# A change to a kernel

A Trainium2 kernel in raw Bass. Each change is traced through the code before it is run; then its result is given, and at the end why.

## The inputs

From the reference program:

~~~python
D_MODEL = 1024
BATCH = 1
SEQ = 256
DEPTH = 2
HEAD_DIM = 64
N_HEADS_SB = 8
N_HEADS_MOBA = 8
W_SB = N_HEADS_SB * HEAD_DIM
W_MOBA = N_HEADS_MOBA * HEAD_DIM
N_BRANCH = 2
IN_COLS = 3 * W_SB + 3 * W_MOBA + N_BRANCH * D_MODEL
SB_Q_BLOCK = 128
MOBA_BLOCK = 256
MOBA_TOPK = 3
MOBA_Q_CHUNK = 16
REL_BUCKETS = 32
REL_MAX_DIST = 128
D_FF = 3584
N_EXPERTS = 8
TOP_K = 2
D_FF_EXPERT = 3584
N_DENSE = (DEPTH + 1) // 2
N_MOE = DEPTH // 2
N_MOD = 6
EPS = 1e-6
NEG_INF = -1e30
kernel_name = 'hybrid_stickbreak_moba_moe_block'
_drawn_inputs = setup_inputs
def setup_inputs(seed: int = 0) -> dict:
    key = jax.random.key(seed)
    ks = jax.random.split(key, 20)
    f32 = jnp.float32
    def w(k, shape, fan_in, mult=1.0):
        return jax.random.normal(k, shape, f32) * (mult * fan_in ** -0.5)
    def gain(k, shape):
        return 1.0 + 0.05 * jax.random.normal(k, shape, f32)
    return {
        'x': jax.random.normal(ks[0], (BATCH, SEQ, D_MODEL), f32),
        'c': jax.random.normal(ks[1], (BATCH, D_MODEL), f32),
        'w_mod': w(ks[2], (DEPTH, D_MODEL, N_MOD * D_MODEL), D_MODEL, 0.5),
        'b_mod': 0.01 * jax.random.normal(ks[3], (DEPTH, N_MOD * D_MODEL), f32),
        'g_mix_pre': gain(ks[4], (DEPTH, D_MODEL)),
        'g_mix_post': gain(ks[5], (DEPTH, D_MODEL)),
        'g_ffn_pre': gain(ks[6], (DEPTH, D_MODEL)),
        'g_ffn_post': gain(ks[7], (DEPTH, D_MODEL)),
        'w_in': w(ks[8], (DEPTH, D_MODEL, IN_COLS), D_MODEL),
        'w_proj_sb': w(ks[9], (DEPTH, W_SB, D_MODEL), W_SB),
        'w_proj_moba': w(ks[10], (DEPTH, W_MOBA, D_MODEL), W_MOBA),
        'w_out': w(ks[11], (DEPTH, D_MODEL, D_MODEL), D_MODEL),
        'rel_bias': 0.5 * jax.random.normal(ks[12], (REL_BUCKETS, N_HEADS_MOBA), f32),
        'w1_dense': w(ks[13], (N_DENSE, D_MODEL, D_FF), D_MODEL),
        'w3_dense': w(ks[14], (N_DENSE, D_MODEL, D_FF), D_MODEL),
        'w2_dense': w(ks[15], (N_DENSE, D_FF, D_MODEL), D_FF),
        'w_router': w(ks[16], (N_MOE, D_MODEL, N_EXPERTS), D_MODEL),
        'w1_moe': w(ks[17], (N_MOE, N_EXPERTS, D_MODEL, D_FF_EXPERT), D_MODEL),
        'w3_moe': w(ks[18], (N_MOE, N_EXPERTS, D_MODEL, D_FF_EXPERT), D_MODEL),
        'w2_moe': w(ks[19], (N_MOE, N_EXPERTS, D_FF_EXPERT, D_MODEL), D_FF_EXPERT),
    }
def setup_inputs(seed=0):
    import zlib
    import numpy as np
    out = dict(_drawn_inputs(seed))
    spreads = {}
    factors = {}
    for name, (base, spread) in spreads.items():
        noise = np.random.default_rng([zlib.crc32(name.encode()), seed]).standard_normal(out[name].shape)
        drawn = base * np.exp(spread * noise) if base else spread * noise
        out[name] = __import__('jax').numpy.asarray(drawn.astype(out[name].dtype))
    for name, factor in factors.items():
        out[name] = (out[name] * factor).astype(out[name].dtype)
    return out
~~~

## The kernel

This version passes the check below. Parts that the changes do not touch are left out, as marked.

~~~python
from contextlib import ExitStack
import concourse.bass as bass
from concourse import mybir
F32 = mybir.dt.float32
F32R = mybir.dt.float32r
I32 = mybir.dt.int32
ALU = mybir.AluOpType
ACT = mybir.ActivationFunctionType
AX = mybir.AxisListType.X
P = 128
D = 1024
KC = D // P
S = 256
C = S // P
DH = 64
HEADS = 8
DEPTH = 2
NB = 512
UNIT = 2048
FF = 3584
FBLK = FF // NB
E = 8
EXTRA = 3
ITEMS = E + EXTRA
BUCKETS = 32
BLK = 10
MIX_UNITS = 28
FFN_UNITS = 6 * FBLK
RAW = 6
SPLIT = 3
LEAD = 2
MODS = 48
# ... lines 33 to 38 stand in the diff
MIX0 = 0
FFN0 = MIX0 + MIX_UNITS
MIX1 = FFN0 + FFN_UNITS
MOE0 = MIX1 + MIX_UNITS
FFN_BASE = [0, 2 * FBLK]
def build(nc, x_d, c_d, w_mod, b_mod, g_mix_pre, g_mix_post, g_ffn_pre, g_ffn_post, w_in, w_psb, w_pmo, w_out,
          rel_bias, w1_d, w3_d, w2_d, w_router, w1_m, w3_m, w2_m, onehot_d, dist_scratch, out_d):
    with ExitStack() as ctx:
        def sb(name, shape, dt=F32):
            return ctx.enter_context(nc.sbuf_tensor(name, shape, dt))
        def sem(name):
            return ctx.enter_context(nc.semaphore(name))
        raw = sb("raw", [P, RAW, UNIT])
        whi = sb("whi", [P, SPLIT, UNIT], F32R)
        wlo = sb("wlo", [P, SPLIT, UNIT], F32R)
        mraw = sb("mraw", [P, MRAW, KC, P])
        macc = sb("macc", [P, 2, P])
        x = sb("x", [P, C, D])
        hhi = sb("hhi", [P, KC, S], F32R)
        hlo = sb("hlo", [P, KC, S], F32R)
        ohi = sb("ohi", [P, KC, S], F32R)
        olo = sb("olo", [P, KC, S], F32R)
        wide = sb("wide", [P, 2 * C * D])
        gates = wide[:].rearrange("p (c n) -> p c n", c=C)
        xn = wide[:, 0:C * D].rearrange("p (c n) -> p c n", c=C)
        yacc = wide[:, C * D:2 * C * D].rearrange("p (c n) -> p c n", c=C)
        vals = sb("vals", [P, 2, C, NB])
        h32 = vals[:].rearrange("p b c n -> p (b c n)").rearrange("p (k t) -> p k t", k=KC)
        gat = vals[:, 1, 0, 0:S].rearrange("p (c s) -> p c s", c=C)
        gatT = vals[:, 1, 0, S:2 * S]
        h32e = vals[:, 0, :, :].rearrange("p c n -> p (c n)").rearrange("p (k t) -> p k t", k=KC)
        qk = sb("qk", [P, 4 * 4 * S])
        qkT = qk[:].rearrange("p (b c t) -> p b c t", b=4, c=4)
        merged = qk[:, 0:C * D].rearrange("p (c n) -> p c n", c=C)
        mtmp = qk[:, 2048:3072].rearrange("p (c n) -> p c n", c=C)
        hid = qk[:, 0:C * NB].rearrange("p (c n) -> p c n", c=C)
        silu = qk[:, C * NB:2 * C * NB].rearrange("p (c n) -> p c n", c=C)
        ysb = qk[:, 2048:3072]
        gdiag = qk[:, 3072:4096]
        bias = sb("bias", [P, HEADS, S])
        gate = sb("gate", [P, D])
        eb = sb("eb", [P, 2, 384])
        at = sb("at", [P, 2, 384])
        ident = sb("ident", [P, P])
# ... lines 83 to 86 left out
        modT = sb("modT", [P, DEPTH * MODS])
        colsB = sb("colsB", [P, 72])
        colsM = sb("colsM", [P, DEPTH * MODS])
# ... lines 90 to 105 left out
        rowsM = qk[0:DEPTH * MODS, 2048:2048 + P]
# ... lines 107 to 116 left out
        mraw_full = [sem(f"mraw_full{i}") for i in range(MRAW)]
# ... lines 118 to 123 left out
        mod_evac = sem("mod_evac")
# ... lines 125 to 228 left out
        def mod_product(dve, m, ms):
            dve.wait_ge(mraw_full[ms], 16 * ((m - MOD_FIRST) // MRAW + 1) if isinstance(m, int)
                        else m * (16 // MRAW) + (16 - (MOD_FIRST + ms) * (16 // MRAW)))
# ... lines 232 to 234 left out
        def mod_sum(pool, m, ms):
            pool.wait_ge(mod_prod, m - (MOD_FIRST - 1))
            nc.gpsimd.tensor_tensor(mraw[:, ms, 0:4, :], mraw[:, ms, 0:4, :], mraw[:, ms, 4:8, :], ALU.add)\
                .then_inc(mod_link, 1)
            pool.wait_ge(mod_link, m * 2 - (2 * MOD_FIRST - 1))
            nc.gpsimd.tensor_tensor(mraw[:, ms, 0:2, :], mraw[:, ms, 0:2, :], mraw[:, ms, 2:4, :], ALU.add)\
                .then_inc(mod_link, 1)
            pool.wait_ge(mod_link, m * 2 - (2 * MOD_FIRST - 2))
            wait_at_least(pool, mod_col, m - (MOD_FIRST + 1))
            nc.gpsimd.tensor_tensor(macc[:, ms, :], mraw[:, ms, 0, :], mraw[:, ms, 1, :], ALU.add)\
                .then_inc(mod_acc, 1)
        def mod_column(pe, m, ms):
            pe.wait_ge(mod_acc, m - (MOD_FIRST - 1))
            out = MODB[:, m:m + 1] if isinstance(m, int) else MODB[:, bass.ds(m, 1)]
            nc.tensor.matmul(out, macc[:, ms, :], ones[:, 0:1], start=True, stop=True).then_inc(mod_col, 1)
        def mod_take(dve, first, end, col_count):
            wait_at_least(dve, mod_col, col_count)
            nc.vector.tensor_copy(modT[:, first:end], MODB[:, first:end]).then_inc(mod_evac, 1)
        def mods_of_step(phase, u):
            if phase == 0:
                first = 16 + (2 * u if u < 4 else 4 + u)
                return list(range(first, first + (2 if u < 4 else 1)))
            return [90 + u] if u < 6 else []
# ... lines 258 to 265 left out
        def _(sp):
# ... lines 267 to 286 left out
                n = src.shape[-1]
                sp.dma_start(raw[:, slot(s), :].rearrange("p (k n) -> p k n", n=n), src)\
                    .then_inc(raw_full[slot(s)], 16)
            def load_mod(m, ms, l, col):
                wait_at_least(sp, mod_acc, m - (MOD_FIRST + MRAW - 1))
                cols = slice(col * P, col * P + P) if isinstance(col, int) else bass.ds(col * P, P)
                sp.dma_start(mraw[:, ms, :, :], w_mod[l].rearrange("(k p) n -> p k n", p=P)[:, :, cols])\
                    .then_inc(mraw_full[ms], 16)
            def ffn_unit(ws, b, j):
                if j < 4:
                    return load_up(ws[j // 2], j % 2, b)
                return load_down(ws[2], j - 4, b - 1)
            sp.dma_start(rowsM, b_mod.rearrange("l (m p) -> (l m) p", p=P)).then_inc(small_in, 16)
            for i, g in enumerate([g_mix_pre, g_mix_post, g_ffn_pre, g_ffn_post]):
                sp.dma_start(rowsB[16 * i:16 * i + 16, :], g.rearrange("l (m p) -> (l m) p", p=P))\
                    .then_inc(small_in, 16)
            sp.dma_start(rowsB[64:72, :], c_d.rearrange("b (m p) -> (b m) p", p=P)).then_inc(small_in, 16)
            sp.dma_start(x[:], x_d.rearrange("b (c p) n -> p (b c) n", p=P)).then_inc(x_in, 16)
            sp.dma_start(onehot, onehot_d).then_inc(rel_in, 16)
            sp.wait_ge(relx_set, 1)
            sp.dma_start(relx[0:BUCKETS, :], rel_bias).then_inc(rel_in, 16)
            sp.dma_start(wr[:], w_router[0].rearrange("(k p) e -> p k e", p=P)).then_inc(small_in, 16)
            for i in range(MOD_UNITS):
                cb, kh = divmod(i, 2)
                if i >= RAW:
                    sp.wait_ge(mod_unit, i - RAW + 1)
                sp.dma_start(raw[:, i % RAW, :].rearrange("p (k n) -> p k n", n=NB),
                             w_mod[0, kh * 512:(kh + 1) * 512, cb * NB:(cb + 1) * NB]
                             .rearrange("(k p) n -> p k n", p=P)).then_inc(raw_full[i % RAW], 16)
                if i == 3:
                    sp.wait_ge(dist_sb, 1)
                    sp.dma_start(dist_scratch[:, 0:DIST], distb[:, 0:DIST]).then_inc(dist_out, 16)
                    sp.wait_ge(dist_out, 16)
                    sp.dma_start(hank, bass.AP(dist_scratch.tensor, 0, [[1, P], [384, HEADS], [1, S]]))\
                        .then_inc(hank_in, 16)
            def phase_unit(n):
                if n < FFN0:
                    return load_mix(0, n)
                if n < MIX1:
                    u = n - FFN0
                    return ffn_unit(dense, 0, u) if u < 4 else ffn_unit(dense, FBLK, u - FFN_UNITS + 6)
                return load_mix(1, n - MIX1)
            dense = (w1_d[0], w3_d[0], w2_d[0])
            for s in range(LEAD):
# ... lines 331 to 361 stand in the diff
                for j in range(4):
                    load(MOE0 + j, item * FBLK, ffn_unit(ws, 0, j))
                with sp.Fori(0, FBLK - 1) as t:
                    for j in range(6):
                        load(MOE0 + 4 + j, item * FBLK + t, ffn_unit(ws, t + 1, j))
                for j in range(2):
                    load(MOE0 + FFN_UNITS - 2 + j, item * FBLK, load_down(ws[2], j, FBLK - 1))
            with sp.Fori(0, E) as e:
                load_expert(e, e)
            sp.wait_ge(ctl_done, 1)
            over = sp.value_load(ctli[0:1, 1:2], min_val=0, max_val=EXTRA)
            with sp.If(over > 0):
                with sp.Fori(0, over) as i:
                    e = sp.value_load(ctli[0:1, bass.ds(i + 2, 1)], min_val=0, max_val=E - 1)
                    load_expert(e, i + E)
            items = over + E
            for j in range(LEAD):
                load(MOE0 + j, items * FBLK, load_mix(0, j))
            for j in range(LEAD):
                sp.wait_ge(raw_full[slot(MOE0 + j)], dma_value(MOE0 + j, items * FBLK))
            sp.wait_ge(x_done, 4 * 4)
            sp.dma_start(out_d.rearrange("b (c p) n -> p (b c) n", p=P), x[:]).then_inc(x_out, 16)
            sp.wait_ge(x_out, 16)
        @block.scalar
        def _(act):
            def squares_of_x(q):
                for c in range(C):
                    if q:
                        act.wait_ge(x_done, 4 * (q - 1) + 2 * c + 2)
                        act.wait_ge(rstd_done, C * q)
                        act.wait_ge(xT_done, 4 * q)
                        act.wait_ge(ysq_done, squares[0])
                    elif c == 0:
                        act.wait_ge(x_in, 16)
                    scr = h32[:].rearrange("p k t -> p (k t)")[:, c * D:(c + 1) * D]
                    nc.scalar.activation(scr, x[:, c, :], ACT.Square, accum_out=ss[:, c:c + 1]).then_inc(sq_done, 1)
            def norm(q):
                if q:
                    squares_of_x(q)
                act.wait_ge(xT_done, 4 * q + 2)
                act.wait_ge(ab_done, q + 1)
                act.wait_ge(sq_done, C * (q + 1))
                for k in range(KC):
                    src = bank[k // 4][:, (k % 4) * P:(k % 4 + 1) * P]
                    nc.scalar.activation(h32[:, k, 0:P], src, ACT.Identity, scale=A[:, k:k + 1],
                                         bias=modT[:, SH[q] + k:SH[q] + k + 1]).then_inc(h32a, 1)
                if q < 3:
                    act.wait_ge(h32a, KC * (q + 1))
                    nc.scalar.activation(hhi[:, :, 0:P], h32[:, :, 0:P], ACT.Copy).then_inc(hhi_done, 1)
                    act.wait_ge(h32b, KC * (q + 1))
                    nc.scalar.activation(hhi[:, :, P:S], h32[:, :, P:S], ACT.Copy).then_inc(hhi_done, 1)
# ... lines 413 to 518 left out
            norm(0)
# ... lines 520 to 523 left out
            norm(1)
# ... lines 525 to 543 left out
            norm(2)
            mixer(1)
            out_squares(2)
            norm(3)
# ... lines 548 to 586 left out
        def _(dve):
# ... lines 588 to 597 left out
            def norm(q):
                link(nc.vector.tensor_tensor(modT[:, SH[q]:SH[q] + 16], modT[:, SH[q]:SH[q] + 16],
                                             colsM[:, SH[q]:SH[q] + 16], ALU.add))
                nc.vector.scalar_tensor_tensor(A[:], modT[:, SC[q]:SC[q] + KC], 1.0,
                                               colsB[:, G_PRE[q]:G_PRE[q] + KC], ALU.add, ALU.mult)\
                    .then_inc(ab_done, 1)
                if q:
                    normed(q)
                dve.wait_ge(xT_done, 4 * q + 4)
                dve.wait_ge(sq_done, C * (q + 1))
                dve.wait_ge(ab_done, q + 1)
                for k in range(KC):
                    src = bank[2 + k // 4][:, (k % 4) * P:(k % 4 + 1) * P]
                    nc.vector.tensor_scalar(h32[:, k, P:S], src, A[:, k:k + 1], modT[:, SH[q] + k:SH[q] + k + 1],
                                            ALU.mult, ALU.add).then_inc(h32b, 1)
                if q < 3:
                    for c in range(C):
                        dve.wait_ge(hhi_done, C * q + c + 1)
                        if c:
                            dve.wait_ge(h32b, KC * (q + 1))
                        nc.vector.tensor_tensor(hlo[:, :, c * P:(c + 1) * P], h32[:, :, c * P:(c + 1) * P],
                                                hhi[:, :, c * P:(c + 1) * P].bitcast(F32), ALU.subtract)\
                            .then_inc(hlo_done, 1)
# ... lines 621 to 652 left out
            def mixer(l):
# ... lines 654 to 659 left out
                        dve.wait_ge(z_done, n + 1)
                        if p < 4:
                            nc.vector.tensor_scalar(at[:, s, :], z[:, 0:384], 0.0, None, ALU.max).then_inc(z_relu, 1)
                            dve.wait_ge(z_relu, 8 * l + 2 * p + s + 1)
                            nc.vector.scalar_tensor_tensor(eb[:, s, :], at[:, s, :], -2.0, z[:, 0:384], ALU.mult,
                                                           ALU.add).then_inc(z_abs, 1)
                        else:
                            h = 2 * (p - 4) + s
                            links[0] += 2
                            nc.vector.tensor_tensor(eb[:, s, 0:S], z[:, 0:S], bias[:, h, :], ALU.add)\
                                .then_inc(dve_link, 1)
                            nc.vector.tensor_tensor(eb[:, s, S:384], z[:, S:384], bias[:, h, P:S], ALU.add)\
                                .then_inc(dve_link, 1)
                            dve.wait_ge(dve_link, links[0])
                            nc.vector.tensor_reduce(nmx[:, 2 * s:2 * s + 1], eb[:, s, 0:S], AX, ALU.max, negate=True)\
                                .then_inc(mo_max, 1)
                            nc.vector.tensor_reduce(nmx[:, 2 * s + 1:2 * s + 2], eb[:, s, S:384], AX, ALU.max,
                                                    negate=True).then_inc(mo_max, 1)
                    for s in range(2):
                        if p < 4:
                            nsb = 8 * l + 2 * p + s
                            dve.wait_ge(sb_ln, 4 * l + p + 1)
                            dve.wait_ge(z_relu, nsb + 1)
                            nc.vector.scalar_tensor_tensor(at[:, s, :], eb[:, s, :], -1.0, at[:, s, :], ALU.mult,
                                                           ALU.subtract).then_inc(sb_sum, 1)
                        else:
                            nmo = 8 * l + 2 * (p - 4) + s
                            dve.wait_ge(mo_exp, 2 * (nmo + 1))
                            link(nc.vector.reciprocal(rs[:, 2 * s:2 * s + 2], rs[:, 2 * s:2 * s + 2]))
                            nc.vector.tensor_scalar(eb[:, s, 0:S], eb[:, s, 0:S], rs[:, 2 * s:2 * s + 1], None,
                                                    ALU.mult).then_inc(mo_p, 1)
                            nc.vector.tensor_scalar(eb[:, s, S:384], eb[:, s, S:384], rs[:, 2 * s + 1:2 * s + 2],
                                                    None, ALU.mult).then_inc(mo_p, 1)
                def after_pv(p):
                    dve.wait_ge(ohi_done, 8 * l + p + 1)
                    nc.vector.tensor_tensor(olo[:, p, :], bank[6][:, 0:S], ohi[:, p, :].bitcast(F32), ALU.subtract)\
                        .then_inc(olo_done, 1)
                for u in range(MIX_UNITS):
                    split_lo(dve, base + u + LEAD)
                    if 7 <= u < 23 and (u - 7) % 2 == 0:
                        after_pv((u - 7) // 2)
                    if 5 <= u < 21 and (u - 5) % 2 == 0:
                        after_scores((u - 5) // 2)
# ... lines 703 to 709 stand in the diff
                        half = u - 20
                        dve.wait_ge(sig_done, C * (l + 1))
                        for c in range(C):
                            dve.wait_ge(unit_used, base + u + 1)
                            nc.vector.tensor_tensor(merged[:, c, half * NB:(half + 1) * NB], bank[2 * half + c][:],
                                                    gates[:, c, half * NB:(half + 1) * NB], ALU.mult)\
                                .then_inc(mg_evac, 1)
                    if 22 <= u < 24:
                        half = u - 22
                        for c in range(C):
                            dve.wait_ge(unit_used, base + u + 1)
                            link(nc.vector.tensor_tensor(mtmp[:, c, :], bank[(4 if half == 0 else 0) + c][:],
                                                         gates[:, c, D + half * NB:D + (half + 1) * NB], ALU.mult))
                            dve.wait_ge(mg_evac, 8 * l + 2 * half + c + 1)
                            cols = slice(half * NB, (half + 1) * NB)
                            nc.vector.tensor_tensor(merged[:, c, cols], merged[:, c, cols], mtmp[:, c, :], ALU.add)\
                                .then_inc(mg_evac, 1)
                    if u == 23:
                        for i in range(4):
                            half, c = divmod(i, 2)
                            dve.wait_ge(mhi_done, 4 * l + i + 1)
                            nc.vector.tensor_tensor(hlo[:, 4 * half:4 * half + 4, c * P:(c + 1) * P],
                                                    bank[[2, 3, 6, 4][i]][:].rearrange("p (k t) -> p k t", k=4),
                                                    hhi[:, 4 * half:4 * half + 4, c * P:(c + 1) * P].bitcast(F32),
                                                    ALU.subtract).then_inc(mlo_done, 1)
                        gate_diag(q)
                    if u == 25:
                        gate_take(q)
            def ffn_g(n, t, units):
                for c in range(n):
                    dve.wait_ge(unit_used, units)
                    dve.wait_ge(silu_done, t * n + (base_of[n] + c + 1))
                    wait_at_least(dve, gT_done, t * n + base_of[n])
                    nc.vector.tensor_tensor(hid[:, c, :], silu[:, c, :], bank[(2 if n == 2 else 1) + c][:], ALU.mult)\
                        .then_inc(g_done, 1)
            def ffn_glo(n, t, c):
                dve.wait_ge(gh_done, t * n + (base_of[n] + c + 1))
                nc.vector.tensor_tensor(olo[:, 0:4, c * P:(c + 1) * P], bank[6][:].rearrange("p (k t) -> p k t", k=4),
                                        ohi[:, 0:4, c * P:(c + 1) * P].bitcast(F32), ALU.subtract)\
                    .then_inc(gl_done, 1)
            def dense_add(t, c, units):
                if True:
                    for half in range(2):
                        k = 2 * c + half
                        if k < 3:
                            dve.wait_ge(yp_done, t * 3 + (k + 1))
                        else:
                            dve.wait_ge(unit_used, units)
                        dve.wait_ge(yadd_done, t * 4 + 1)
                        cols = slice(half * NB, (half + 1) * NB)
                        nc.vector.tensor_tensor(yacc[:, c, cols], yacc[:, c, cols], bank[4 + half][:], ALU.add)\
                            .then_inc(yadd_done, 1)
            base_of = {2: FFN_BASE[0], 1: FFN_BASE[1]}
            nc.vector.memset(ones[:], 1.0).then_inc(const, 1)
            nc.vector.memset(posI[:], -1.0).then_inc(const, 1)
            nc.vector.memset(wI[:], 0.0).then_inc(const, 1)
            dve.wait_ge(cols_ps, 2)
            nc.vector.tensor_copy(colsM[:], bank[4][:, 0:DEPTH * MODS]).then_inc(cols_sb, 1)
            nc.vector.tensor_copy(colsB[:], bank[4][:, P:P + 72]).then_inc(cols_sb, 1)
            dve.wait_ge(dist_ps, 1)
            nc.vector.tensor_copy(distb[:, 0:DIST], bank[5][0:HEADS, 0:DIST]).then_inc(dist_sb, 1)
            dve.wait_ge(cond_done, 1)
            normed(0)
            for i in range(4):
                dve.wait_ge(flip_ps, i + 1)
                nc.vector.tensor_copy(bias[:, 2 * i:2 * i + 2, :].rearrange("p h j -> p (h j)"), bank[4 + i % 2][:])\
                    .then_inc(bias_sb, 1)
            dve.wait_ge(mod_first, 1)
            mod_take(dve, 0, MOD_FIRST, 0)
            dve.wait_ge(mod_evac, 1)
            norm(0)
            for s in range(LEAD):
# ... lines 782 to 790 stand in the diff
                split_lo(dve, FFN0 + j + LEAD)
                mod_product(dve, MODS + j, j % MRAW)
                if j == 3:
                    gate_take(1)
                    ffn_g(2, 0, FFN0 + 4)
            with dve.Fori(0, FBLK - 1) as t:
                for j in range(6):
                    split_lo(dve, FFN0 + 4 + j + LEAD, t)
                    if j == 1:
                        ffn_glo(2, t, 0)
                    if j == 2:
                        ffn_glo(2, t, 1)
                    mod_product(dve, t * 6 + (MODS + 4 + j), j % MRAW)
                    if j == 3:
                        ffn_g(2, t + 1, t * 6 + (FFN0 + 8))
                    if j == 4:
                        dense_add(t, 0, None)
                dense_add(t, 1, t * 6 + (FFN0 + 10))
            for c in range(C):
                ffn_glo(2, FBLK - 1, c)
            for j in range(2):
                split_lo(dve, MIX1 + j)
                m = MODS + 4 + 6 * (FBLK - 1) + j
                mod_product(dve, m, m % MRAW)
                dense_add(FBLK - 1, j, MIX1)
            mod_take(dve, MODS, 90, 90 - MOD_FIRST)
            dve.wait_ge(mod_evac, 4)
            residual(1)
            norm(2)
            mixer(1)
            residual(2)
            norm(3)
            gate_diag(3)
            lg, cand, oh1, oh2, t5, pos, comb, mem = (rt[:, i, :, :] for i in range(8))
            m1, m2, i1, w1, w2 = (rt[:, 10, :, i:i + 1] for i in range(5))
            dlt = rt[:, 8, :, 0:1]
            ex = rt[:, 9, :, 0:1]
            cnt = rt[:, 11, 0, :]
            def wide8(v):
                return v.broadcast_to([P, C, E])
            iota8 = iota[:, 0:E].rearrange("p (a e) -> p a e", a=1).broadcast_to([P, C, E])
            def first_of_largest(values, top, onehot_out):
                link(nc.vector.tensor_reduce(top, values, AX, ALU.max))
                link(nc.vector.tensor_tensor(cand, values, wide8(top), ALU.is_lt))
# ... lines 835 to 922 left out
        def _(pool):
# ... lines 924 to 952 left out
            def norm(q):
                for c in range(C):
                    if q:
                        pool.wait_ge(xn_done, C * q)
                    inv_rms(rstd_done, sq_done, C * q + c + 1, c, 1, c, None)
# ... lines 958 to 968 left out
            def mixer(l):
                for u in range(MIX_UNITS):
# ... lines 971 to 979 left out
                    for m in mods_of_step(l, u):
                        mod_sum(pool, m, m % MRAW)
# ... lines 982 to 1009 left out
            norm(0)
            mixer(0)
            after(0, 0)
            norm(1)
            for j in range(4):
                mod_sum(pool, MODS + j, j % MRAW)
            with pool.Fori(0, FBLK - 1) as t:
                for j in range(6):
                    mod_sum(pool, t * 6 + (MODS + 4 + j), j % MRAW)
            for j in range(2):
                mod_sum(pool, 88 + j, j % MRAW)
            after(1, 4)
            norm(2)
            mixer(1)
            after(2, 6)
            norm(3)
# ... lines 1026 to 1028 left out
        def _(pe):
            def three(out, a_hi, a_lo, b_hi, b_lo, first, last, check=True):
                kw = {} if check else {"skip_group_check": True}
                nc.tensor.matmul(out, a_hi, b_hi, start=first, stop=False, **kw)
# ... lines 1033 to 1056 left out
            def mixer(l):
                base = MIX1 if l else MIX0
                def rows_step(s, a_hi, a_lo, kcs, banks, first, last):
                    w_hi, w_lo = unit(s, NB)
                    for c in range(C):
                        cs = slice(c * P, (c + 1) * P)
                        for k in range(4):
                            ins = three(bank[banks[c]][:], a_hi[:, kcs + k, cs], a_lo[:, kcs + k, cs], w_hi[:, k, :],
                                        w_lo[:, k, :], first and k == 0, last and k == 3)
# ... lines 1066 to 1108 left out
                for u in range(MIX_UNITS):
# ... lines 1110 to 1119 left out
                            w_hi, w_lo = unit(s, NB)
                            for cc in range(4):
                                out = bank[2 * (j % 2) + cc // 2][:, (cc % 2) * S:(cc % 2 + 1) * S]
                                cols = slice(cc * P, (cc + 1) * P)
                                for k in range(4):
                                    kk = 4 * kh + k
                                    ins = three(out, w_hi[:, k, cols], w_lo[:, k, cols], hhi[:, kk, :], hlo[:, kk, :],
                                                kh == 0 and k == 0 and cc % 2 == 0, kh == 1 and k == 3, check=False)
                        else:
                            b2 = 2 * (j % 2)
                            ins = rows_step(s, hhi, hlo, 4 * kh, (b2, b2 + 1), kh == 0, kh == 1)
                        ins.then_inc(unit_used, 1)
                    elif u < 24:
                        half = u % 2
                        branch = (u - 20) // 2
                        if u == 20:
                            pe.wait_ge(blk_evac, 2 * BLK * (l + 1))
                            pe.wait_ge(olo_done, 8 * l + 4)
                        if u == 22:
                            pe.wait_ge(olo_done, 8 * l + 8)
                        if u == 23:
                            pe.wait_ge(mg_evac, 8 * l + 2)
                        banks = [(0, 1), (2, 3), (4, 5), (0, 1)][u - 20]
                        rows_step(s, ohi, olo, 4 * branch, banks, True, True).then_inc(unit_used, 1)
                    else:
                        half, kh = divmod(u - 24, 2)
                        if u == 24:
                            pe.wait_ge(mlo_done, 4 * l + 2)
                            pe.wait_ge(mg_evac, 8 * (l + 1))
                        if u == 25:
                            pe.wait_ge(mlo_done, 4 * l + 4)
                        banks = [(0, 1), (2, 3)][half]
                        rows_step(s, hhi, hlo, 4 * kh, banks, kh == 0, kh == 1).then_inc(unit_used, 1)
                    if 7 <= u < 23 and (u - 7) % 2 == 0:
                        weighted((u - 7) // 2)
                    if 6 <= u < 22 and (u - 6) % 2 == 0:
                        arguments((u - 6) // 2)
                    if 5 <= u < 21 and (u - 5) % 2 == 0:
                        if u == 5:
                            pe.wait_ge(blk_evac, 2 * (BLK * l + 2))
                        if u == 7:
                            pass
                        if u == 13:
                            pe.wait_ge(blk_evac, 2 * (BLK * l + 5))
# ... lines 1164 to 1175 stand in the diff
                            pe.wait_ge(mg_evac, 8 * l + 4 + 2 * half + c + 1)
                            for k in range(4):
                                kk = 4 * half + k
                                ins = nc.tensor.transpose(bank[[2, 3, 6, 4][i]][:, k * P:(k + 1) * P],
                                                          merged[:, c, kk * P:(kk + 1) * P], ident[:])
# ... lines 1181 to 1186 stand in the diff
                for c in range(n):
                    cs = slice(c * P, (c + 1) * P)
                    for k in range(4):
                        ins = three(bank[banks + c][:], hhi[:, 4 * kh + k, cs], hlo[:, 4 * kh + k, cs], w_hi[:, k, :],
                                    w_lo[:, k, :], kh == 0 and k == 0, kh == 1 and k == 3)
                ins.then_inc(unit_used, 1)
            def hidden_T(n, t, c):
                pe.wait_ge(g_done, t * n + (base_of[n] + c + 1))
                wait_at_least(pe, gl_done, t * n + (base_of[n] + c))
                for k in range(4):
                    ins = nc.tensor.transpose(bank[6][:, k * P:(k + 1) * P], hid[:, c, k * P:(k + 1) * P], ident[:])
                ins.then_inc(gT_done, 1)
            def dense_down(t, s, r):
                pe.wait_ge(gl_done, t * 2 + 2)
                use(s + 1, r)
                for c in range(C):
                    cs = slice(c * P, (c + 1) * P)
                    for half in range(2):
                        if c:
                            pe.wait_ge(yadd_done, t * 4 + (half + 1) + 1)
                        else:
                            pe.wait_ge(yadd_done, t * 4 + 1)
                        for k in range(4):
                            w_hi, w_lo = unit(s + k // 2, D)
                            cols = slice(half * NB, (half + 1) * NB)
                            ins = three(bank[4 + half][:], ohi[:, k, cs], olo[:, k, cs], w_hi[:, k % 2, cols],
                                        w_lo[:, k % 2, cols], k == 0, k == 3)
                            if k % 2 and c and half:
                                ins.then_inc(unit_used, 1)
                        if not (c and half):
                            ins.then_inc(yp_done, 1)
            def expert_down(t, s, r, part, last=False):
                use(s, r)
                w_hi, w_lo = unit(s, D)
                for k in range(2):
                    kk = 2 * part + k
                    for half in range(2):
                        cols = slice(half * NB, (half + 1) * NB)
                        ins = three(bank[4 + half][:], ohi[:, kk, 0:P], olo[:, kk, 0:P], w_hi[:, k, cols],
                                    w_lo[:, k, cols], False, last and k == 1, check=False)
                ins.then_inc(unit_used, 1)
            base_of = {2: FFN_BASE[0], 1: FFN_BASE[1]}
            pe.wait_ge(const, 8)
            pe.wait_ge(small_in, 16 * 7)
            nc.tensor.transpose(bank[4][:, 0:DEPTH * MODS], rowsM, ident[0:DEPTH * MODS, 0:DEPTH * MODS])\
                .then_inc(cols_ps, 1)
            nc.tensor.transpose(bank[4][:, P:P + 72], rowsB, ident[0:72, 0:72]).then_inc(cols_ps, 1)
            pe.wait_ge(rel_in, 32)
            nc.tensor.matmul(bank[5][0:HEADS, 0:DIST], relx, onehot, start=True, stop=True).then_inc(dist_ps, 1)
            transposes(0)
            pe.wait_ge(cond_done, 1)
            for i in range(MOD_UNITS):
                cb, kh = divmod(i, 2)
                pe.wait_ge(raw_full[i % RAW], 16 * (i // RAW + 1))
                if cb >= 2 and kh == 0:
                    pe.wait_ge(mod_row, cb - 1)
                for k in range(4):
                    ins = nc.tensor.matmul(bank[6 + cb % 2][0:1, :], cond[:, 4 * kh + k:4 * kh + k + 1],
                                           raw[:, i % RAW, k * NB:(k + 1) * NB], start=kh == 0 and k == 0,
                                           stop=kh == 1 and k == 3)
                ins.then_inc(mod_unit, 1)
                if i in (5, 7):
                    pe.wait_ge(hank_in, 16)
                    pe.wait_ge(cols_sb, 2)
                    pe.wait_ge(dist_sb, 1)
                    if i == 7:
                        pe.wait_ge(bias_sb, 2)
                    for t in range(2):
                        h = 2 * (t + (i - 5))
                        nc.tensor.matmul(bank[4 + t][:], flip, hank[:, h:h + 2, :].rearrange("p h j -> p (h j)"),
                                         start=True, stop=True).then_inc(flip_ps, 1)
            for m in range(MOD_FIRST):
                if m == 0:
                    pe.wait_ge(mod_row, 4)
                ins = nc.tensor.matmul(MODB[:, m:m + 1], modrow[:, m * P:(m + 1) * P], ones[0:1, 0:1], start=True,
                                       stop=True)
            ins.then_inc(mod_first, 1)
            mixer(0)
            transposes(1)
            pe.wait_ge(hlo_done, C * 2)
            for j in range(4):
# ... lines 1268 to 1276 stand in the diff
                    if j == 0:
                        pe.wait_ge(silu_done, t * 2 + 2)
                    if j == 2:
                        pe.wait_ge(g_done, t * 2 + 2)
                    if j < 4:
                        up(2, FFN0 + 4 + j, t, j % 2, 2 * (j // 2))
                    if j == 1:
                        hidden_T(2, t, 0)
                    if j == 2:
# ... lines 1286 to 1296 stand in the diff
            transposes(3)
            pe.wait_ge(h32a, KC * 4)
            pe.wait_ge(h32b, KC * 4)
            pe.wait_ge(gate_sb, 6)
            for c in range(C):
                for k in range(KC):
                    ins = nc.tensor.matmul(bank[4][:, c * E:(c + 1) * E], h32[:, k, c * P:(c + 1) * P], wr[:, k, :],
                                           start=k == 0, stop=k == KC - 1)
            ins.then_inc(lg_done, 1)
            pe.wait_ge(mem_done, 1)
            mem = rt[:, 7, :, :]
            b5 = bank[5]
            nc.tensor.matmul(b5[:, 0:E], upper[:], mem[:, 0, :], start=True, stop=True)
            nc.tensor.matmul(b5[:, E:2 * E], ones[:], mem[:, 0, :], start=True, stop=False)
            nc.tensor.matmul(b5[:, E:2 * E], upper[:], mem[:, 1, :], start=False, stop=True)
            nc.tensor.matmul(b5[:, 2 * E:3 * E], ones[:], mem[:, 0, :], start=True, stop=False)
            nc.tensor.matmul(b5[:, 2 * E:3 * E], ones[:], mem[:, 1, :], start=False, stop=True).then_inc(pos_done, 1)
            def gather(item):
                pe.wait_ge(gat_done, item * 2 + 2)
                for half in range(2):
                    for k in range(4):
                        kk = 4 * half + k
                        for c in range(C):
                            ins = nc.tensor.matmul(bank[2 + half][:, k * P:(k + 1) * P], xn[:, c, kk * P:(kk + 1) * P],
                                                   gat[:, c, :], start=c == 0, stop=c == C - 1)
                    ins.then_inc(gath_done, 1)
            def slots_T(item):
                for c in range(C):
                    ins = nc.tensor.transpose(bank[7][:, c * P:(c + 1) * P], gat[:, c, :], ident[:])
                ins.then_inc(gatT_ps, 1)
            gather(0)
            slots_T(0)
            pe.wait_ge(cnt_sb, 1)
            gate_rows(3)
            nc.tensor.matmul(bank[6][0:1, 0:1], ones[:, 0:1], ones[:, 0:1], start=True, stop=True).then_inc(comb_ps, 1)
            def expert(i):
                pe.wait_ge(elo_done, i + 1)
                pe.wait_ge(gatT_sb, i + 1)
                for j in range(4):
                    if j == 0:
                        pe.wait_ge(silu_done, i * FBLK + base_of[1])
                    if j == 2:
                        pe.wait_ge(g_done, i * FBLK + base_of[1])
                    up(1, MOE0 + j, i * FBLK, j % 2, j // 2)
# ... lines 1341 to 1410 left out
~~~

## The check

Each version is built for the chip and then run in the instruction-level simulator with its race detector on. The run must end, and the outputs must be finite and agree with the reference within bounds. A version can fail by a data race, a semaphore race, a deadlock, NaN or inf, wrong values, a read of memory that it has not written, or a refusal by the build. The simulator fills memory that was never written with NaN and refuses most reads of bytes that still belong to an earlier tile.

## Change 1, to the kernel above

~~~diff
--- before.py
+++ after.py
@@ -33,6 +33,7 @@
 MOD_FIRST = 16
 MOD_UNITS = 8
 MRAW = 2
+MOD_LAG = 4
 EPS = 1e-6
 NEG = -1e30
 DIST = S + P - 1
@@ -331,31 +332,34 @@
                 load(s, 0, phase_unit(s))
             for u in range(MIX_UNITS):
                 load(u + LEAD, 0, phase_unit(u + LEAD))
-                for m in mods_of_step(0, u):
-                    load_mod(m, m % MRAW, 0, m)
+                if u >= MOD_LAG:
+                    for m in mods_of_step(0, u - MOD_LAG):
+                        load_mod(m, m % MRAW, 0, m)
             for j in range(4):
                 s = FFN0 + j + LEAD
                 load(s, 0, ffn_unit(dense, 0, j + LEAD) if j + LEAD < 4 else ffn_unit(dense, 1, j + LEAD - 4))
-                load_mod(MODS + j, j % MRAW, 1, j)
+                m = MODS + j - MOD_LAG
+                load_mod(m, m % MRAW, 0, m)
             with sp.Fori(0, FBLK - 2) as t:
                 for j in range(6):
                     jj = j + LEAD
                     src = ffn_unit(dense, t + 1, jj) if jj < 6 else ffn_unit(dense, t + 2, jj - 6)
                     load(FFN0 + 4 + jj, t, src)
-                    load_mod(t * 6 + (MODS + 4 + j), j % MRAW, 1, t * 6 + (4 + j))
+                    load_mod(t * 6 + (MODS + 4 + j - MOD_LAG), j % MRAW, 1, t * 6 + (4 + j - MOD_LAG))
             for j in range(6):
                 jj = j + LEAD
                 src = ffn_unit(dense, FBLK - 1, jj) if jj < 6 else ffn_unit(dense, FBLK, jj - 2)
                 load(FFN0 + 4 + jj + 6 * (FBLK - 2), 0, src)
-                m = MODS + 4 + 6 * (FBLK - 2) + j
+                m = MODS + 4 + 6 * (FBLK - 2) + j - MOD_LAG
                 load_mod(m, m % MRAW, 1, m - MODS)
             for j in range(2):
                 load(MIX1 + j, 0, load_mix(1, j))
-                m = MODS + 4 + 6 * (FBLK - 1) + j
+                m = MODS + 4 + 6 * (FBLK - 1) + j - MOD_LAG
                 load_mod(m, m % MRAW, 1, m - MODS)
             for u in range(MIX_UNITS - LEAD):
                 load(MIX1 + u + LEAD, 0, load_mix(1, u + LEAD))
-                for m in mods_of_step(1, u):
+                m = 90 + u - MOD_LAG
+                if m < DEPTH * MODS:
                     load_mod(m, m % MRAW, 1, m - MODS)
             def load_expert(e, item):
                 ws = (w1_m[0, e], w3_m[0, e], w2_m[0, e])
@@ -703,7 +707,7 @@
                     for m in mods_of_step(l, u):
                         mod_product(dve, m, m % MRAW)
                     if u == 22:
-                        first, end = [(MOD_FIRST, 43), (90, 96)][l]
+                        first, end = [(MOD_FIRST, 42), (90, 96)][l]
                         mod_take(dve, first, end, end - MOD_FIRST)
                         dve.wait_ge(mod_evac, [2, 5][l])
                     if 20 <= u < 22:
@@ -782,9 +786,9 @@
                 split_lo(dve, s)
             mixer(0)
             residual(0)
-            mod_take(dve, 43, MODS, MODS - MOD_FIRST)
+            norm(1)
+            mod_take(dve, 42, MODS, MODS - MOD_FIRST)
             dve.wait_ge(mod_evac, 3)
-            norm(1)
             gate_diag(1)
             nc.vector.memset(yacc[:], 0.0).then_inc(yadd_done, 1)
             for j in range(4):
@@ -1164,12 +1168,13 @@
                         scores((u - 5) // 2)
                     if u in (6, 14):
                         pe.wait_ge(blk_evac, 2 * (BLK * l + (3 if u == 6 else 6)))
-                    for m in mods_of_step(l, u):
-                        if l == 0 and u in (0, 23):
-                            pe.wait_ge(mod_evac, 1 if u == 0 else 2)
-                        if l == 1 and u == 0:
-                            pe.wait_ge(mod_evac, 4)
-                        mod_column(pe, m, m % MRAW)
+                    if l == 0 and u in (1, 23):
+                        pe.wait_ge(mod_evac, 1 if u == 1 else 2)
+                    if l == 1 and u == 1:
+                        pe.wait_ge(mod_evac, 4)
+                    if u:
+                        for m in mods_of_step(l, u - 1):
+                            mod_column(pe, m, m % MRAW)
                     if u == 23:
                         for i in range(4):
                             half, c = divmod(i, 2)
@@ -1181,6 +1186,8 @@
                             ins.then_inc(mT_done, 1)
                     if u == 25:
                         gate_rows(2 * l)
+                if l == 0:
+                    mod_column(pe, MODS - 1, 1)
             def up(n, s, r, kh, banks):
                 use(s, r)
                 w_hi, w_lo = unit(s, NB)
@@ -1268,9 +1275,10 @@
                 up(2, FFN0 + j, 0, j % 2, 2 * (j // 2))
                 if j == 2:
                     gate_rows(1)
-                if j == 0:
+                if j == 1:
                     pe.wait_ge(mod_evac, 3)
-                mod_column(pe, MODS + j, j % MRAW)
+                if j:
+                    mod_column(pe, MODS + j - 1, (j - 1) % MRAW)
             pe.wait_ge(gate_sb, 4)
             with pe.Fori(0, FBLK - 1) as t:
                 for j in range(6):
@@ -1286,11 +1294,11 @@
                         hidden_T(2, t, 1)
                     if j == 4:
                         dense_down(t, FFN0 + 8, t)
-                    mod_column(pe, t * 6 + (MODS + 4 + j), j % MRAW)
+                    mod_column(pe, t * 6 + (MODS + 3 + j), (j + 1) % MRAW)
             for c in range(C):
                 hidden_T(2, FBLK - 1, c)
             dense_down(FBLK - 1, FFN0 + 4 + 6 * (FBLK - 1), 0)
-            for j in range(2):
+            for j in range(-1, 2):
                 mod_column(pe, MODS + 4 + 6 * (FBLK - 1) + j, j % MRAW)
             transposes(2)
             mixer(1)
~~~

### Trace

1. The diff, in order.
- `MOD_LAG = 4` is new.
- SP: every `load_mod` moves four steps later (`mraw`, `mraw_full`, a wait on `mod_acc`).
- DVE at u == 22, l == 0: the first take ends at column 42 instead of 43 (`modT`, `MODB`, `mod_col`, `mod_evac`).
- DVE after `residual(0)`: `norm(1)` now precedes `mod_take(42..48)`.
- PE mixer: columns run one step later, and the `mod_evac` waits move to u == 1 and stay at 23. `mod_column(47, slot 1)` follows mixer(0).
- PE FFN: columns lag by one, the evac-3 wait moves to j == 1, the loop slot is `(j + 1) % MRAW`, and the tail covers three columns.

2. Is each modulation loaded once, into the right slot, from the right column?
- Mixer 0: u = 4 loads step 0 (16, 17), u = 8 loads step 4 (24), u = 27 loads step 23 (43).
- FFN j = 0..3 loads 44..47 from layer 0. 44 + j has the parity of m, and `m % MRAW` is used.
- Fori, t = 0..4: m = 48 + 6t + j, layer 1 column 6t + j, slot j % 2. t = 0 gives 48..53 and t = 4 gives 72..77.
- The next six give 78..83, the two after them 84 and 85, and mixer 1 gives 86 + u for u = 0..9, which is 86..95.
- Coverage is complete, with no double load and parity kept.

3. Is a slot overwritten early? `load_mod` waits for `mod_acc` at m - 17. Counting from 16, that is the final sum of m - 2, the slot's previous owner. Product 52 in slot 0 waits for 52*8 + 16 - 128 = 304 = 16*19, and 52 is the 19th load of slot 0. Only one load per slot is in flight, so two DMAs cannot mix their sixteenths on one `mraw_full`.

4. Do the later loads starve SP or close a cycle through the six raw slots?
- For a step-u modulation SP first loads unit u + 6, which replaces unit u in `raw`. DVE's `split_lo` handles u + 2 at step u, so unit u was split at step u - 2, ahead of `mod_product`.
- Step 0: unit 6 needs unit 0, which is split in the LEAD prologue.
- Step 27 (m = 47): unit 33 needs 27, split at step 25.
- FFN: m = 48 follows unit FFN0 + 6, needing FFN0. In general m follows FFN0 + 6 + (m - 48), while DVE has already reached split FFN0 + (m - 48) + 2.
- m = 86 (t = 5, j = 4) follows MIX1 + 2, needing FFN0 + 38, split at t = 5, j = 2.
- m = 89 follows MIX1 + 5, needing FFN0 + 41. m = 95 follows MIX1 + 11, needing MIX1 + 5, split at step 3.
- A margin of two units remains throughout. The `load` and split bodies are left out; the printed indices leave no cycle.

5. Does the later column make Pool and PE wait on each other? `mod_sum` waits for `mod_col` at m - 17, which is column m - 2. Sum 18 (step 1) needs column 16, issued at PE step 1 after its unit. PE step 1 needs unit 1 split, already done in the prologue. DVE product 20 needs load 20, sum 18, column 16, hence PE step 1, and DVE step 2 splits unit 4, needing unit 1 used anyway. For single steps, sum 30 needs column 28 (step 8, PE step 9), before Pool step 10. No cycle.

6. Is the reduced take at u = 22 consistent? It waits for 42 - 16 = 26 columns, so 16..41. Column 41 belongs to step 21 and is issued at PE step 22. PE step 22 waits for `olo_done` 8, given by `after_pv(7)` at DVE step 21. Product 42 before the take needs sum 40 and column 38, PE step 19. PE then waits for `mod_evac` 2 at u == 23 before column 42, so PE writes of modulation columns do not overlap the DVE read. The Trainium skill's PSUM page calls for such a guard by bank, not address.

7. Does `norm(1)` read anything not yet taken? The definitions of `SH` and `SC` are left out. With 48 columns per layer and six groups of eight, its 16 columns are 24..39, below 42. `dve.wait_ge(mod_evac, 2)` at u == 22 orders the copy first. ACT's bias reads lie in 24..31. The new take writes 42..47, disjoint from both. `gate_diag(1)`, which would use 40..47, still follows the wait for 3. Column 42 is in the second take, so no column is skipped.

8. Could moving `norm(1)` ahead of the take hang?
- `norm(1)` waits for `xT_done` from PE `transposes(1)`, behind `mod_column(47, 1)`. That needs sum 47, fed by DVE product 47 at step 27, earlier than `residual(0)`.
- ACT's `norm(1)` needs `ab_done` and the transposes.
- PE asks for `mod_evac` 3 only after `up` at j == 1, whose units FFN0 and FFN0 + 1 are split before DVE's FFN loop. The take waits for 32 columns, through 47, already issued.
- This closes.

9. Can the postponed take collide in PSUM? The bank of `MODB` is in an omitted line. Between column 47 and column 48 PE runs `transposes(1)`, whose results are read from banks 0..3, and `up` for j = 0 and 1, both into banks 0 and 1. `gate_rows(1)` at j == 2 comes after the evac-3 wait. Earlier, PE step 0 writes units before evac 1 is awaited at u == 1, into banks 0 and 1, and the next printed scores come at u = 5. Whether `MODB` could sit in those banks is answered by the mixer: columns persist over steps that overwrite banks 0..3, so it cannot.

10. FFN column indices. j = 1, 2, 3 give 48, 49, 50 in slots 0, 1, 0. The loop gives 51 + 6t + j: t = 0, j = 0 is 51 in slot 1; t = 5, j = 5 is 86 in slot 0. The tail j = -1, 0, 1 gives 87, 88, 89 with -1 % 2 = 1, then 0 and 1. Mixer 1 gives 90..95 at u = 1..6, after evac 4.

11. Is the tail free of a cycle, with columns 87..89 behind `dense_down(6)`? Product 88 needs sum 86, column 84, loop t = 5, j = 3. `dense_add(6, 0)` follows and releases the second half of `dense_down`. Product 89 needs sum 87, column 85, also in the loop. `split_lo(MIX1 + 1)` needs unit FFN0 + 40 used, which needs `yadd_done` 27, and `dense_add(6, 0)` supplies it first. Sum 89 needs column 87, after `dense_down(6)`, and nothing in `dense_down` needs sum 89. The take waits for 74 columns, through 89.

12. Weighing: the counts agree at every boundary and no cycle appears. The riskiest new access is the DVE read of `MODB` in `mod_take(42..48)` behind `norm(1)`; it is closed by `pe.wait_ge(mod_evac, 3)` at j == 1 ahead of column 48. The remaining doubt lies in omitted bodies. The forecast is a pass.

Verdict before the run: it passes the check (chance of passing: 90 in 100).

### Result

The version passed the check.

## Why change 1 passed

A near version deadlocked:

~~~text
DeadlockException: Deadlock detected!
simulate(): machine quiescent with 23 timeline(s) still parked — deadlock:
  core 0 I-200: parked on SemWait { wait: SyncWait { sync_type: semaphore, id: 109, ant_name: Some("lo_done"), wait_mode: sem_ge_imm, wait_value: Some(27), wait_reg: None }, receive_overhead_ns: 0 }
  core 0 I-2069: parked on SemWait { wait: SyncWait { sync_type: semaphore, id: 168, ant_name: Some("mhi_done"), wait_mode: sem_ge_imm, wait_value: Some(1), wait_reg: None }, receive_overhead_ns: 7 }
[cut]
~~~

From that version to this one:

~~~diff
--- before.py
+++ after.py
@@ -1176,6 +1176,4 @@
                         for m in mods_of_step(l, u - 1):
                             mod_column(pe, m, m % MRAW)
-                if l == 0:
-                    mod_column(pe, MODS - 1, 1)
                     if u == 23:
                         for i in range(4):
@@ -1189,4 +1187,6 @@
                     if u == 25:
                         gate_rows(2 * l)
+                if l == 0:
+                    mod_column(pe, MODS - 1, 1)
             def up(n, s, r, kh, banks):
                 use(s, r)
~~~

The place that could most easily break is the end of the PE `mixer` loop, where column 47 is added. `if l == 0:` with `mod_column(pe, MODS - 1, 1)` stands at the indentation of `for u in range(MIX_UNITS):`, after `if u == 23:` and `if u == 25:`. Those two blocks therefore stay in the loop, and column 47 follows it once.

The near version put the same two lines before `if u == 23:`. At that indentation they end the loop, and the deeper `if u == 23:` and `if u == 25:` become part of `if l == 0:`, run with u = 27. No `merged` transpose is issued, so `mT_done` is not raised and `gate_rows(2 * l)` is lost. DVE at u == 23 stays in `dve.wait_ge(mhi_done, 4 * l + i + 1)`, which is 1 for l = 0, i = 0: the value in the message. PE then needs `mlo_done` 2 at u == 24.

The wait for `lo_done` 27 fits unit 26, which DVE splits only at step 24. Its engine is not named; SP is likely. The body that raises `mhi_done` is left out.

The lag itself holds because loads, products, sums and columns keep the same count and slot parity, and `mod_evac` 1, 2, 3 and 4 fence the `MODB` reads that later columns follow. The rule comes from the code: a wait needs its increment to be issued.

The trace in hindsight. The forecast was right. Steps 5, 6, 8 and 11 decided it: the recounts of column 41 at PE step 22, 32 columns for the second take, and `yadd_done` 27 before `dense_add(6, 1)` all hold. Step 8 uses that column 47 follows the mixer loop, but no step tests that the `u == 23` and `u == 25` blocks remain inside it, which is where the near version failed. Step 4 rests on the left-out `load` and split bodies, step 7 on the left-out `SH` and `SC`, and step 9 infers the bank of `MODB`. The pass settles these doubts for the simulator; a chip run is not run.

To carry over. When a statement is added at the level of an unrolled Python loop, check that every later block keyed on the loop variable is still inside the loop, because an instruction that is never emitted leaves its waiters parked. When a pipeline stage is lagged, recount slot parity and each take's column count at every loop boundary.
